# RMS-norm row statistics: square root on ScalarE with the reciprocal moved to VectorE, new handshake semaphores, and a rewritten slot index in the down projection

A Trainium2 kernel in raw Bass, reviewed for correctness before it was run.

## The reference

~~~python
import math
import jax
import jax.numpy as jnp
from jax import lax
import numpy as np
D_MODEL = 1024
BATCH = 1
SEQ = 512
DEPTH = 1
CHUNK = 64
Q_BLOCK = 128
ROPE_THETA = 10000.0
NORM_EPS = 1e-6
DA_HEADS = 4
DA_QK_DIM = 64
DA_V_DIM = 2 * DA_QK_DIM
DA_WIDTH = DA_HEADS * DA_V_DIM
HG_HEADS = 4
HG_DIM = 128
HG_WIDTH = HG_HEADS * HG_DIM
RW_HEADS = 8
RW_DIM = 64
RW_WIDTH = RW_HEADS * RW_DIM
RW_DECAY_LORA = 64
RW_A_LORA = 64
RW_V_LORA = 32
RW_GATE_LORA = 128
RW_GN_EPS = 64e-5
RW_COLS = (RW_WIDTH, RW_WIDTH, RW_WIDTH, RW_DECAY_LORA, RW_A_LORA, RW_GATE_LORA)
RW_SHIFT_WIDTH = sum(RW_COLS)
RW_SPLIT_IDX = tuple(np.cumsum(RW_COLS)[:-1].tolist())
N_BRANCHES = 3
FFN_HIDDEN = -(-8 * D_MODEL // (3 * 256)) * 256
ADA_WIDTH = 6 * D_MODEL
COL_SIZES = (
    2 * DA_HEADS * DA_QK_DIM, 2 * DA_HEADS * DA_QK_DIM, DA_WIDTH,
    HG_WIDTH, HG_WIDTH, HG_WIDTH, HG_WIDTH,
    RW_SHIFT_WIDTH,
    N_BRANCHES * D_MODEL,
)
IN_COLS = sum(COL_SIZES)
SPLIT_IDX = tuple(np.cumsum(COL_SIZES)[:-1].tolist())
kernel_name = "chunk_causal_hybrid_diffattn_hgrn2_rwkv7"
def rms_norm(x, w, eps=NORM_EPS):
    xf = x.astype(jnp.float32)
    y = xf * lax.rsqrt(jnp.mean(xf * xf, axis=-1, keepdims=True) + eps)
    return (y * w.astype(jnp.float32)).astype(x.dtype)
def rope_tables(positions):
    inv_freq = ROPE_THETA ** (-jnp.arange(0, DA_QK_DIM, 2, dtype=jnp.float32) / DA_QK_DIM)
    ang = positions.astype(jnp.float32)[..., None] * inv_freq
    return jnp.cos(ang), jnp.sin(ang)
def apply_rope(x, cos, sin):
    cos = cos[:, :, None, None, :]
    sin = sin[:, :, None, None, :]
    x1, x2 = jnp.split(x, 2, axis=-1)
    return jnp.concatenate([x1 * cos - x2 * sin, x2 * cos + x1 * sin], axis=-1)
def diff_attention(q, k, v, cos, sin, lam_vecs, subln_w, layer_idx):
    Bn, Sn = q.shape[0], q.shape[1]
    q = apply_rope(q.reshape(Bn, Sn, DA_HEADS, 2, DA_QK_DIM).astype(jnp.float32), cos, sin) * (DA_QK_DIM ** -0.5)
    k = apply_rope(k.reshape(Bn, Sn, DA_HEADS, 2, DA_QK_DIM).astype(jnp.float32), cos, sin)
    v = v.reshape(Bn, Sn, DA_HEADS, DA_V_DIM).astype(jnp.float32)
    lam_init = 0.8 - 0.6 * math.exp(-0.3 * layer_idx)
    lv = lam_vecs.astype(jnp.float32)
    lam = jnp.exp(jnp.sum(lv[0] * lv[1])) - jnp.exp(jnp.sum(lv[2] * lv[3])) + lam_init
    outs = []
    for blk in range(Sn // Q_BLOCK):
        start = blk * Q_BLOCK
        end = start + Q_BLOCK
        s = jnp.einsum('bqhme,bkhme->bhmqk', q[:, start:end], k[:, :end])
        q_chunk = (start + jnp.arange(Q_BLOCK)) // CHUNK
        k_chunk = jnp.arange(end) // CHUNK
        allowed = k_chunk[None, :] <= q_chunk[:, None]
        p = jax.nn.softmax(jnp.where(allowed, s, -jnp.inf), axis=-1)
        pd = p[:, :, 0] - lam * p[:, :, 1]
        outs.append(jnp.einsum('bhqk,bkhd->bqhd', pd, v[:, :end]))
    o = jnp.concatenate(outs, axis=1)
    o = rms_norm(o, subln_w) * (1.0 - lam_init)
    return o.reshape(Bn, Sn, DA_WIDTH)
def hgrn2(f_pre, i_in, q_in, g_in, lb, norm_w):
    Bn, Sn = f_pre.shape[0], f_pre.shape[1]
    nc = Sn // CHUNK
    z = f_pre.astype(jnp.float32)
    lb = lb.astype(jnp.float32)
    log_f = jnp.logaddexp(jnp.log(lb), jnp.log1p(-lb) + jax.nn.log_sigmoid(z))
    key = (1.0 - lb) * jax.nn.sigmoid(-z)
    def to_chunks(t):
        return t.astype(jnp.float32).reshape(Bn, nc, CHUNK, HG_HEADS, HG_DIM).transpose(1, 0, 3, 2, 4)
    causal = jnp.tril(jnp.ones((CHUNK, CHUNK), dtype=bool))
    def chunk_step(state, inp):
        qc, kc, vc, lfc = inp
        b = jnp.cumsum(lfc, axis=2)
        rel = jnp.where(causal[:, :, None], b[:, :, :, None, :] - b[:, :, None, :, :], -jnp.inf)
        scores = jnp.einsum('bhqd,bhkd,bhqkd->bhqk', qc, kc, jnp.exp(rel))
        o_intra = jnp.einsum('bhqk,bhkv->bhqv', scores, vc)
        o_inter = jnp.einsum('bhqd,bhdv->bhqv', qc * jnp.exp(b), state)
        b_last = b[:, :, -1:, :]
        new_state = jnp.exp(b_last)[:, :, 0, :, None] * state + jnp.einsum(
            'bhkd,bhkv->bhdv', kc * jnp.exp(b_last - b), vc)
        return new_state, o_intra + o_inter
    s0 = jnp.zeros((Bn, HG_HEADS, HG_DIM, HG_DIM), jnp.float32)
    _, o = lax.scan(chunk_step, s0, (to_chunks(q_in), to_chunks(key), to_chunks(i_in), to_chunks(log_f)))
    o = o.transpose(1, 0, 3, 2, 4).reshape(Bn, Sn, HG_HEADS, HG_DIM)
    g = jax.nn.silu(g_in.astype(jnp.float32)).reshape(Bn, Sn, HG_HEADS, HG_DIM)
    return (rms_norm(o, norm_w) * g).reshape(Bn, Sn, HG_WIDTH)
def rwkv7(u, mu, w0, w2, a0, a2, g2, k_k, k_a, r_k, gn_w, gn_b, v_first, v_res):
    Bn, Sn = u.shape[0], u.shape[1]
    u = u.astype(jnp.float32)
    u_prev = jnp.pad(u, ((0, 0), (1, 0), (0, 0)))[:, :-1]
    u = u + (u_prev - u) * mu
    r, k, v, w_lo, a_lo, g_lo = jnp.split(u, RW_SPLIT_IDX, axis=-1)
    w = -jax.nn.softplus(-(w0 + jnp.tanh(w_lo) @ w2)) - 0.5
    decay = jnp.exp(-jnp.exp(w))
    a = jax.nn.sigmoid(a0 + a_lo @ a2)
    g = jax.nn.sigmoid(g_lo) @ g2
    if v_res is None:
        v_first = v
    else:
        v0, v1, v2 = v_res
        v = v + (v_first - v) * jax.nn.sigmoid(v0 + (v @ v1) @ v2)
    def heads(t):
        return t.reshape(Bn, Sn, RW_HEADS, RW_DIM)
    kk = heads(k * k_k)
    kk = kk * lax.rsqrt(jnp.maximum(jnp.sum(kk * kk, axis=-1, keepdims=True), 1e-24))
    k = k * (1.0 + (a - 1.0) * k_a)
    r_h, k_h, v_h, w_h, a_h = heads(r), heads(k), heads(v), heads(decay), heads(a)
    def step(state, inp):
        r_t, w_t, k_t, v_t, kk_t, a_t = inp
        sa = jnp.einsum('bhvk,bhk->bhv', state, -kk_t)
        state = (state * w_t[:, :, None, :] + sa[..., None] * (kk_t * a_t)[:, :, None, :]
                 + v_t[..., None] * k_t[:, :, None, :])
        return state, jnp.einsum('bhvk,bhk->bhv', state, r_t)
    s0 = jnp.zeros((Bn, RW_HEADS, RW_DIM, RW_DIM), jnp.float32)
    xs = tuple(t.transpose(1, 0, 2, 3) for t in (r_h, w_h, k_h, v_h, kk, a_h))
    _, o = lax.scan(step, s0, xs)
    o = o.transpose(1, 0, 2, 3)
    mean = jnp.mean(o, axis=-1, keepdims=True)
    var = jnp.mean(jnp.square(o - mean), axis=-1, keepdims=True)
    o = (o - mean) * lax.rsqrt(var + RW_GN_EPS) * gn_w.reshape(RW_HEADS, RW_DIM) + gn_b.reshape(RW_HEADS, RW_DIM)
    o = o + jnp.sum(r_h * k_h * r_k, axis=-1, keepdims=True) * v_h
    return o.reshape(Bn, Sn, RW_WIDTH) * g, v_first
def setup_inputs(seed: int = 0) -> dict:
    key = jax.random.key(seed)
    keys = jax.random.split(key, 40)
    counter = [0]
    def nk():
        counter[0] += 1
        return keys[counter[0] - 1]
    def normal(shape, scale):
        return jax.random.normal(nk(), shape, jnp.float32) * scale
    L, D = DEPTH, D_MODEL
    x = normal((BATCH, SEQ, D), 1.0)
    c = normal((BATCH, D), 1.0)
    offset = jax.random.randint(nk(), (BATCH, 1), 0, 1024, dtype=jnp.int32)
    positions = offset + jnp.arange(SEQ, dtype=jnp.int32)[None, :]
    return {
        "x": x,
        "c": c,
        "positions": positions,
        "ada_w": normal((L, D, ADA_WIDTH), 0.5 * D ** -0.5),
        "ada_b": normal((L, ADA_WIDTH), 0.01),
        "norm_mix_w": 1.0 + normal((L, D), 0.05),
        "norm_ffn_w": 1.0 + normal((L, D), 0.05),
        "w_in": normal((L, D, IN_COLS), D ** -0.5),
        "da_lambda": normal((L, 4, DA_QK_DIM), 0.1),
        "da_subln_w": 1.0 + normal((L, DA_V_DIM), 0.05),
        "hg_lb": normal((L, HG_WIDTH), 0.5),
        "hg_norm_w": 1.0 + normal((L, HG_DIM), 0.05),
        "rw_mu": jax.random.uniform(nk(), (L, RW_SHIFT_WIDTH), jnp.float32, 0.0, 1.0),
        "rw_w0": jax.random.uniform(nk(), (L, RW_WIDTH), jnp.float32, -6.0, -1.0),
        "rw_w2": normal((L, RW_DECAY_LORA, RW_WIDTH), RW_DECAY_LORA ** -0.5),
        "rw_a0": normal((L, RW_WIDTH), 0.1),
        "rw_a2": normal((L, RW_A_LORA, RW_WIDTH), RW_A_LORA ** -0.5),
        "rw_g2": normal((L, RW_GATE_LORA, RW_WIDTH), RW_GATE_LORA ** -0.5),
        "rw_k_k": 0.85 + normal((L, RW_WIDTH), 0.05),
        "rw_k_a": 1.0 + normal((L, RW_WIDTH), 0.05),
        "rw_r_k": normal((L, RW_HEADS, RW_DIM), 0.1),
        "rw_gn_w": 1.0 + normal((L, RW_WIDTH), 0.05),
        "rw_gn_b": normal((L, RW_WIDTH), 0.01),
        "rw_v0": normal((L - 1, RW_WIDTH), 0.1),
        "rw_v1": normal((L - 1, RW_WIDTH, RW_V_LORA), RW_WIDTH ** -0.5),
        "rw_v2": normal((L - 1, RW_V_LORA, RW_WIDTH), RW_V_LORA ** -0.5),
        "w_branch_a": normal((L, DA_WIDTH, D), DA_WIDTH ** -0.5),
        "w_branch_b": normal((L, HG_WIDTH, D), HG_WIDTH ** -0.5),
        "w_branch_c": normal((L, RW_WIDTH, D), RW_WIDTH ** -0.5),
        "w_out": normal((L, D, D), D ** -0.5),
        "ffn_w_in": normal((L, D, 2 * FFN_HIDDEN), D ** -0.5),
        "ffn_w_out": normal((L, FFN_HIDDEN, D), FFN_HIDDEN ** -0.5),
        "final_norm_w": 1.0 + normal((D,), 0.05),
    }
def reference(x, c, positions, ada_w, ada_b, norm_mix_w, norm_ffn_w, w_in, da_lambda, da_subln_w,
              hg_lb, hg_norm_w, rw_mu, rw_w0, rw_w2, rw_a0, rw_a2, rw_g2, rw_k_k, rw_k_a, rw_r_k,
              rw_gn_w, rw_gn_b, rw_v0, rw_v1, rw_v2, w_branch_a, w_branch_b, w_branch_c, w_out,
              ffn_w_in, ffn_w_out, final_norm_w):
    dt = x.dtype
    cos, sin = rope_tables(positions)
    lb_all = jnp.cumsum(jax.nn.softmax(hg_lb.astype(jnp.float32), axis=0), axis=0)
    lb_all = lb_all - lb_all[0]
    c_act = jax.nn.silu(c.astype(jnp.float32))
    v_first = None
    for l in range(DEPTH):
        ada = c_act @ ada_w[l].astype(jnp.float32) + ada_b[l].astype(jnp.float32)
        shift1, scale1, gate1, shift2, scale2, gate2 = [t[:, None, :] for t in jnp.split(ada, 6, axis=-1)]
        h = rms_norm(x, norm_mix_w[l]).astype(jnp.float32) * (1.0 + scale1) + shift1
        u = h.astype(dt) @ w_in[l]
        da_q, da_k, da_v, hg_f, hg_i, hg_q, hg_g, rw_u, gates = jnp.split(u, SPLIT_IDX, axis=-1)
        o_a = diff_attention(da_q, da_k, da_v, cos, sin, da_lambda[l], da_subln_w[l], l)
        o_b = hgrn2(hg_f, hg_i, hg_q, hg_g, lb_all[l], hg_norm_w[l])
        v_res = None if l == 0 else (rw_v0[l - 1], rw_v1[l - 1], rw_v2[l - 1])
        o_c, v_first = rwkv7(rw_u, rw_mu[l], rw_w0[l], rw_w2[l], rw_a0[l], rw_a2[l], rw_g2[l],
                             rw_k_k[l], rw_k_a[l], rw_r_k[l], rw_gn_w[l], rw_gn_b[l], v_first, v_res)
        g_a, g_b, g_c = jnp.split(jax.nn.sigmoid(gates.astype(jnp.float32)), N_BRANCHES, axis=-1)
        merged = g_a * (o_a @ w_branch_a[l]) + g_b * (o_b @ w_branch_b[l]) + g_c * (o_c @ w_branch_c[l])
        mix = merged.astype(dt) @ w_out[l]
        x = x + (gate1 * mix).astype(dt)
        h = rms_norm(x, norm_ffn_w[l]).astype(jnp.float32) * (1.0 + scale2) + shift2
        gate_h, up_h = jnp.split(h.astype(dt) @ ffn_w_in[l], 2, axis=-1)
        ffn = (jax.nn.silu(gate_h) * up_h) @ ffn_w_out[l]
        x = x + (gate2 * ffn).astype(dt)
    return rms_norm(x, final_norm_w)
_drawn_inputs = setup_inputs
def setup_inputs(seed=0):
    import zlib
    import numpy as np
    out = dict(_drawn_inputs(seed))
    spreads = {}
    factors = {'ada_b': 4.685,
     'norm_mix_w': 3.206,
     'norm_ffn_w': 11.448,
     'da_lambda': 5.679,
     'da_subln_w': 49.309,
     'hg_norm_w': 29.911,
     'rw_w2': 7.924,
     'rw_a0': 8.0,
     'rw_k_k': 200.0,
     'rw_k_a': 7.813,
     'rw_gn_w': 64.0,
     'rw_gn_b': 200.0}
    for name, (base, spread) in spreads.items():
        noise = np.random.default_rng([zlib.crc32(name.encode()), seed]).standard_normal(out[name].shape)
        drawn = base * np.exp(spread * noise) if base else spread * noise
        out[name] = jnp.asarray(drawn.astype(out[name].dtype))
    for name, factor in factors.items():
        out[name] = (out[name] * factor).astype(out[name].dtype)
    return out
~~~

## The kernel before

This version passed the check below.

Parts that the change does not touch are left out, as marked.

~~~python
from contextlib import ExitStack
import concourse.bass as bass
from concourse import mybir
F32 = mybir.dt.float32
F32R = mybir.dt.float32r
U8 = mybir.dt.uint8
I32 = mybir.dt.int32
ALU = mybir.AluOpType
ACT = mybir.ActivationFunctionType
AX_X = mybir.AxisListType.X
P = 128
D = 1024
T = 512
KC = D // P
TB = T // P
FFN = 2816
EPS = 1e-6
GN_EPS = 64e-5
DECAY = 0.6065306597126334
LAM_INIT = 0.2
TWO_PI = 6.283185307179586
TURN = (6.28125, 0.0019350051879882812, 3.0198680e-07)
ROUND = 12582912.0
LEVELS = 7
DA_Q, DA_K, DA_V, HG_F, HG_I, HG_Q, HG_G, RW_U, GATES = 0, 512, 1024, 1536, 2048, 2560, 3072, 3584, 5376
V_MU, V_W0, V_A0, V_KK, V_KA, V_RK, V_GNW, V_GNB, V_HGN, V_SUB, V_NM, V_NF, V_C, V_ADAB = (
    0, 14, 18, 22, 26, 30, 34, 38, 42, 43, 44, 52, 60, 68)
NVEC = 116
C_ID, C_PERM, C_ONES, C_BLK, C_MASK, C_MA, C_MB, C_LOW = 0, 128, 256, 384, 512, 1024, 1152, 1280
C_FREQ, C_EPS, C_GEPS, C_HPI, C_SEL, C_SELT = 1408, 1409, 1410, 1411, 1412, 1444
NCONST = C_SELT + 512
EARLY = [("rw lora", 4), ("rw kk", 4), ("rw bonus", 4)] + [(("rw sums", n), 4) for n in range(4)]
# ... lines 33 to 35 left out
ADA_AT_BRANCH = ((0, 0), (0, 2), (1, 2), (2, 2), (3, 2))
U_Z, U_HQ, U_HG, U_QK, U_GATES, N_EARLY = 0, 4, 8, 12, 20, 44
# ... lines 38 to 44 left out
FIRST_ADA = (0, 4, 1, 5, 2, 6, 3, 7)
RAW = 3
RING = 2
BANKS = 8
def panel_stream(w_in, ada_w, wbr, w_out, f_in, f_out):
    def stationary(w, col, kc=KC):
        return w.rearrange("(k p) n -> p k n", p=P)[:, 0:kc, col:col + 256]
    def moving(w, half, col):
        return w.rearrange("(k p) n -> p k n", p=P)[:, 4 * half:4 * half + 4, col:col + 512]
    out = [("ada", stationary(ada_w, 256 * n)) for n in FIRST_ADA]
# ... lines 55 to 203 left out
def build(nc, x, ada_w, w_in, wba, wbb, wbc, w_out, f_in, f_out, w2, a2, g2,
# ... lines 205 to 207 left out
    with ExitStack() as ctx:
        def sb(name, shape, dt=F32):
            return ctx.enter_context(nc.sbuf_tensor(name, shape, dt))
# ... lines 211 to 226 left out
        early_out = nc.dram_tensor("early_out", (N_EARLY, P, T), F32, kind="Internal").ap()
# ... lines 228 to 242 left out
        R = at("R", 16, [P, 4, T])
        K = at("K", 24, [P, 4, T])
        V = at("V", 32, [P, 4, T])
        A = at("A", 40, [P, 4, T])
        B = at("B", 48, [P, 4, T])
# ... lines 248 to 256 left out
        SC = [at("sc0", 78, [P, 4, T]), at("sc1", 0, [P, 4, T])]
        X = at("X", 8, [P, 2, T])
        XT = at("XT", 12, [P, 2, T])
        LX = at("LX", 86, [P, 2, T])
        rhs_u = at("rhs_u", 90, [P, 2, 256])
        U = at("U", 92, [P, 2, 256])
        M = at("M", 94, [P, 4, 64])
# ... lines 264 to 267 left out
        Z = at("Z", 40, [P, 4, T])
# ... lines 269 to 275 left out
        ST = at("ST", 80, [P, TB, 4, P])
# ... lines 277 to 299 left out
        h_tmp2 = at("h_tmp2", 32, [P, 2, T])
        hid = at("hid", 16, [P, FFN // P, T])
        d_hi = at("d_hi", 60, [P, 4, T], F32R)
        d_lo = at("d_lo", 68, [P, 4, T], F32R)
# ... lines 304 to 306 left out
        psum = [ctx.enter_context(nc.psum_tensor(f"bank{b}", [P, T], F32)) for b in range(BANKS)]
        bank_full = [ctx.enter_context(nc.semaphore(f"bank{b}_full")) for b in range(BANKS)]
        bank_free = [ctx.enter_context(nc.semaphore(f"bank{b}_free")) for b in range(BANKS)]
        raw_loaded = [ctx.enter_context(nc.semaphore(f"raw{s}_loaded")) for s in range(RAW)]
        def sem(name):
            return ctx.enter_context(nc.semaphore(name))
        s_act_step = sem("act_step")
        s_angles = sem("angles")
        s_c_act = sem("c_act")
        s_constants_in = sem("constants_in")
        s_cos_sin = sem("cos_sin")
        s_d_hi = sem("d_hi")
        s_d_lo = sem("d_lo")
        s_da_hi = sem("da_hi")
        s_da_lo = sem("da_lo")
        s_da_out = sem("da_out")
        s_da_p = sem("da_p")
        s_da_rstd = sem("da_rstd")
        s_da_sq = sem("da_sq")
        s_down_k = sem("down_k")
        s_dve_step = sem("dve_step")
        s_ffn_sig = sem("ffn_sig")
        s_final_rstd = sem("final_rstd")
        s_final_weight_in = sem("final_weight_in")
        s_gate_bias_in = sem("gate_bias_in")
        s_gmul = sem("gmul")
        s_h_hi = sem("h_hi")
        s_h_lo = sem("h_lo")
        s_hg_neg_abs = sem("hg_neg_abs")
        s_hg_e_b = sem("hg_e_b")
        s_hg_e_last = sem("hg_e_last")
        s_hg_e_left = sem("hg_e_left")
        s_hg_e_rel = sem("hg_e_rel")
        s_hg_hi = sem("hg_hi")
        s_hg_k_left = sem("hg_k_left")
        s_hg_key = sem("hg_key")
        s_hg_last = sem("hg_last")
        s_hg_left = sem("hg_left")
# ... lines 345 to 416 left out
        def slot_released(eng, m):
# ... lines 418 to 420 left out
            else:
                eng.wait_ge({"panel used": s_panel_used, "down k": s_down_k}[kind], what)
        def ada_slot(n):
            return (n if n >= 8 else FIRST_ADA.index(n)) % 2
# ... lines 425 to 439 left out
        def blocks(tile):
            return tile[:, :, :].rearrange("p a (b t) -> p (a b) t", t=P)
        ident = cst[:, C_ID:C_ID + P]
        ones = cst[:, C_ONES:C_ONES + P]
        pair_ones = cst[:, C_BLK:C_BLK + P]
        SS, RSTD, OM_MU, OM_KA, BREF, BLAST, FAC, HLAST, MX, RS, LR, NLAM, SUBW, NB, SUM = (
            0, 4, 8, 22, 26, 42, 58, 74, 90, 96, 98, 100, 101, 104, 110)
# ... lines 447 to 452 left out
        def _(sp):
            sp.dma_start(vrow[:, :], vecs).then_inc(s_vectors_in, 16)
            sp.dma_start(cst[:, :], consts).then_inc(s_constants_in, 16)
            for n, (kind, src) in enumerate(panels):
                if n >= RAW:
# ... lines 458 to 513 left out
        def _(act):
# ... lines 515 to 534 left out
                    evicted[0] += 1
                    act.wait_ge(*full("early", u))
                    if u >= 2:
                        act.wait_ge(*spilled(u - 2))
                    do(stage[:, u % 2, :], bank_of("early", u)[:, :], ACT.Copy).then_inc(free_sem("early", u), 1)
                    act.wait_ge(*freed("early", u))
                    act.dma_start(early_out[u], stage[:, u % 2, :]).then_inc(s_spilled[u % 2], 16)
            def norm(k, src, dst):
                for tb in range(TB):
                    if k:
                        act.wait_ge(s_x1_ready, TB + tb + 1)
                    else:
                        act.wait_ge(s_x_in[tb], 16)
                    do(dst[:, tb, :], src[:, tb, :], ACT.Square, accum_out=col(SS + tb)).then_inc(s_act_step, 1)
                    act.wait_ge(s_act_step, up(s_act_step))
                    do(col(RSTD + tb), col(SS + tb), ACT.Ln, scale=1.0 / D, bias=cst[:, C_EPS:C_EPS + 1])\
                        .then_inc(s_act_step, 1)
                    act.wait_ge(s_act_step, up(s_act_step))
                    do(col(RSTD + tb), col(RSTD + tb), ACT.Exp, scale=-0.5).then_inc(s_act_step, 1)
                    act.wait_ge(s_act_step, up(s_act_step))
                    do(dst[:, tb, :], src[:, tb, :], ACT.Copy, scale=col(RSTD + tb)).then_inc(s_normed, 1)
                    act.wait_ge(s_normed, up(s_normed))
                for kc in range(KC):
                    if by_act(k, kc):
                        act.wait_ge(s_gmul, kc // 2 + 1 if k == 0 else 5)
                        act.wait_ge(*full("h", k, kc))
                        if kc >= 2:
                            act.wait_ge(s_h_lo, 8 * k + kc - 1)
                        do(h_ring(k, kc), bank_of("h", k, kc)[:, :], ACT.Identity, scale=gmul[:, k, kc:kc + 1],
                           bias=ada_cols[:, 24 * k + kc:24 * k + kc + 1]).then_inc(free_sem("h", k, kc), 1)
                    act.wait_ge(*freed("h", k, kc))
                    do(hhi[:, kc, :], h_ring(k, kc), ACT.Copy).then_inc(s_h_hi, 1)
                    act.wait_ge(s_h_hi, up(s_h_hi))
            act.wait_ge(*freed("vectors"))
            do(ca[:, :], vc[:, V_C:V_C + KC], ACT.Silu).then_inc(s_c_act, 1)
# ... lines 570 to 573 left out
            for n in range(7):
                split_hi()
                for b in (2 * n, 2 * n + 1):
                    act.wait_ge(*full("rw", b))
                    ps = bank_of("rw", b)
                    if b >= 2:
                        act.wait_ge(*freed("rw", b - 2))
                    elif b == 0:
                        act.wait_ge(s_u_prev_zero, 1)
                    do(u_prev[:, b % 2, 1:T + 1], ps[:, :], ACT.Copy, scale=vc[:, V_MU + b:V_MU + b + 1])\
                        .then_inc(s_rw_prev, 1)
                    act.wait_ge(s_rw_prev, up(s_rw_prev))
# ... lines 586 to 591 left out
            for c in range(4):
                act.wait_ge(*full("rw w", c))
                ps = bank_of("rw w", c)
                do(decay[:, c, :], ps[:, :], ACT.Sigmoid, bias=vc[:, V_W0 + c:V_W0 + c + 1]).then_inc(free_sem("rw w", c), 1)
                act.wait_ge(*freed("rw w", c))
            act.wait_ge(s_rw_k_k, 4)
            for c in range(4):
                act.wait_ge(*full("rw a", c))
                ps = bank_of("rw a", c)
                do(B[:, c, :], ps[:, :], ACT.Sigmoid, bias=vc[:, V_A0 + c:V_A0 + c + 1]).then_inc(free_sem("rw a", c), 1)
                act.wait_ge(*freed("rw a", c))
            early("rw kk")
# ... lines 604 to 611 left out
            act.wait_ge(s_rw_sums, 1)
            do(tmp[:, :, :], cum[:, :, :], ACT.Exp, scale=-DECAY).then_inc(s_rw_e_r, 1)
            act.wait_ge(s_rw_e_r, up(s_rw_e_r))
            do(decay[:, :, :], decay[:, :, :], ACT.Exp, scale=-DECAY).then_inc(s_rw_e_a, 1)
            act.wait_ge(s_rw_e_a, up(s_rw_e_a))
            early(("rw sums", 2))
            do(cum[:, :, :], cum[:, :, :], ACT.Exp, scale=DECAY).then_inc(s_rw_e_bk, 1)
            act.wait_ge(s_rw_e_bk, up(s_rw_e_bk))
            do(blk16(FAC), blk16(FAC), ACT.Exp, scale=-DECAY).then_inc(s_rw_factor, 1)
            act.wait_ge(s_rw_factor, up(s_rw_factor))
            early(("rw sums", 3))
            act.wait_ge(s_rw_state, 1)
            for c in range(TB):
# ... lines 625 to 630 left out
                for g in range(2):
                    act.wait_ge(*full("rw n", c, g))
                    ps = bank_of("rw n", c, g)
                    do(LX[:, g, :], ps[:, :], ACT.Copy, scale=-1.0).then_inc(free_sem("rw n", c, g), 1)
                    act.wait_ge(*freed("rw n", c, g))
                early(("rw x", c))
# ... lines 637 to 642 left out
                for what, dst in (("rw r", rhs_u), ("rw u", U)):
                    for g in range(2):
                        act.wait_ge(*full(what, c, g))
                        ps = bank_of(what, c, g)
                        do(dst[:, g, :], ps[:, 0:256], ACT.Copy, scale=-1.0 if dst is rhs_u else 1.0)\
                            .then_inc(free_sem(what, c, g), 1)
                        act.wait_ge(*freed(what, c, g))
# ... lines 650 to 662 left out
            for c in range(4):
# ... lines 664 to 667 left out
                act.wait_ge(*freed("rw var", c))
            do(epi[:, :, :], epi[:, :, :], ACT.Exp, scale=-0.5).then_inc(s_rw_rstd, 1)
            act.wait_ge(s_rw_rstd, up(s_rw_rstd))
            early("rw g")
# ... lines 672 to 683 left out
            act.wait_ge(s_hg_neg_abs, 1)
            do(q_lev[:, :, :], Hk[:, :, :], ACT.Exp).then_inc(s_act_step, 1)
            act.wait_ge(s_act_step, up(s_act_step))
            do(q_lev[:, :, :], q_lev[:, :, :], ACT.Ln, bias=1.0).then_inc(s_hg_ln, 1)
            act.wait_ge(s_hg_ln, up(s_hg_ln))
            early("hg z")
            act.wait_ge(s_hg_ls_less_z, 1)
            do(Hk[:, :, :], Hk[:, :, :], ACT.Exp).then_inc(s_hg_key, 1)
            act.wait_ge(s_hg_key, up(s_hg_key))
            act.wait_ge(s_hg_in, 16)
            do(Hg[:, :, :], Hg[:, :, :], ACT.Silu).then_inc(s_hg_silu, 1)
            act.wait_ge(s_hg_silu, up(s_hg_silu))
            act.wait_ge(s_hg_last, 1)
            do(blk16(HLAST), blk16(HLAST), ACT.Exp).then_inc(s_hg_e_last, 1)
            act.wait_ge(s_hg_e_last, up(s_hg_e_last))
            for i in range(LEVELS):
                act.wait_ge(s_hg_rel, i + 1)
                do(Z[:, :, :], Z[:, :, :], ACT.Abs).then_inc(s_act_step, 1)
                act.wait_ge(s_act_step, up(s_act_step))
                do(Z[:, :, :], Z[:, :, :], ACT.Exp, scale=-1.0).then_inc(s_hg_e_rel, 1)
                act.wait_ge(s_hg_e_rel, up(s_hg_e_rel))
                early(("hg sc", i + 1))
            act.wait_ge(s_hg_lev, LEVELS)
            do(Z[:, :, :], Hb[:, :, :], ACT.Exp).then_inc(s_hg_e_b, 1)
            act.wait_ge(s_hg_e_b, up(s_hg_e_b))
            early("hg left")
            act.wait_ge(s_hg_left, 1)
            do(Z[:, :, :], Z[:, :, :], ACT.Exp, scale=-1.0).then_inc(s_hg_e_left, 1)
            act.wait_ge(s_hg_e_left, up(s_hg_e_left))
            for c in range(TB):
# ... lines 714 to 725 left out
            for h in range(4):
                act.wait_ge(*full("hg ss", h))
                ps = bank_of("hg ss", h)
                do(Z[:, h, :], ps[:, :], ACT.Ln, scale=1.0 / P, bias=cst[:, C_EPS:C_EPS + 1])\
                    .then_inc(free_sem("hg ss", h), 1)
                act.wait_ge(*freed("hg ss", h))
            do(Z[:, :, :], Z[:, :, :], ACT.Exp, scale=-0.5).then_inc(s_hg_rstd, 1)
            act.wait_ge(s_hg_rstd, up(s_hg_rstd))
            act.wait_ge(s_hg_out, 4)
# ... lines 735 to 743 left out
            act.wait_ge(s_lam_dot, 2)
            do(col(LR, 2), col(LR, 2), ACT.Exp).then_inc(s_lam_exp, 1)
            act.wait_ge(s_lam_exp, up(s_lam_exp))
            split_hi()
# ... lines 748 to 752 left out
            for t_ in range(4 * TB + 4):
                n = (t_ % TB + 1) * P
                if t_ < 4 * TB:
                    for m in range(2):
# ... lines 757 to 759 left out
                        ps = bank_of("da s", t_, m)
                        do(prob[:, t_ % 3, m, 0:n], ps[:, 0:n], ACT.Exp, scale=0.125, bias=col(NB + 2 * (t_ % 3) + m),
                           accum_out=col(SUM + 2 * (t_ % 3) + m)).then_inc(free_sem("da s", t_, m), 1)
                        act.wait_ge(*freed("da s", t_, m))
# ... lines 764 to 769 left out
                h = t_ // 4 - 1
                if h >= 0 and t_ % 4 == 1:
                    if h:
                        act.wait_ge(s_da_lo, h)
# ... lines 774 to 778 left out
                    act.wait_ge(s_da_sq, up(s_da_sq))
                elif h >= 0 and t_ % 4 == 2:
                    act.wait_ge(*full("da ss", h))
                    ps = bank_of("da ss", h)
                    do(att2[:, :], ps[:, :], ACT.Ln, scale=1.0 / P, bias=cst[:, C_EPS:C_EPS + 1])\
                        .then_inc(free_sem("da ss", h), 1)
                    act.wait_ge(*freed("da ss", h))
                    do(att2[:, :], att2[:, :], ACT.Exp, scale=-0.5).then_inc(s_da_rstd, 1)
                    act.wait_ge(s_da_rstd, up(s_da_rstd))
                elif h >= 0 and t_ % 4 == 3:
                    act.wait_ge(s_da_out, h + 1)
                    do(oa_hi[:, h, :], att[:, :], ACT.Copy).then_inc(s_da_hi, 1)
# ... lines 791 to 804 left out
            norm(1, x1, x1_norm)
            for j in range(FFN // 256):
                for which in range(2):
                    split_hi()
                    if which == 0:
                        for m in range(2):
# ... lines 811 to 813 left out
                                act.wait_ge(*freed("ffn", j - 1, 1, m))
                            do(f_tmp[:, m, :], ps[:, :], ACT.Sigmoid).then_inc(s_ffn_sig, 1)
                            act.wait_ge(s_ffn_sig, up(s_ffn_sig))
            for j in range(FFN // 256):
                for k in range(2):
                    kk = 2 * j + k
                    if kk >= 4:
                        act.wait_ge(s_down_k, kk - 3)
                    do(d_hi[:, kk % 4, :], hid[:, kk, :], ACT.Copy).then_inc(s_d_hi, 1)
                    act.wait_ge(s_d_hi, up(s_d_hi))
                split_hi()
            for tb in range(TB):
                act.wait_ge(s_x2_ready, 2 * tb + 2)
                do(y[:, tb, :], x1[:, tb, :], ACT.Square, accum_out=col(SS + tb)).then_inc(s_act_step, 1)
                act.wait_ge(s_act_step, up(s_act_step))
                do(col(RSTD + tb), col(SS + tb), ACT.Ln, scale=1.0 / D, bias=cst[:, C_EPS:C_EPS + 1])\
                    .then_inc(s_act_step, 1)
                act.wait_ge(s_act_step, up(s_act_step))
                do(col(RSTD + tb), col(RSTD + tb), ACT.Exp, scale=-0.5).then_inc(s_final_rstd, 1)
                act.wait_ge(s_final_rstd, up(s_final_rstd))
            assert split_next[0] >= len(weights), (split_next, len(weights))
        @block.vector
        def _(dve):
            v = nc.vector
            stream_next, split_next, taken = [0], [0], [0]
            def tt(out_, a, b, op):
                return v.tensor_tensor(out_, a, b, op)
            def stt(out_, a, s_, b, op0, op1):
                return v.scalar_tensor_tensor(out=out_, in0=a, scalar=s_, in1=b, op0=op0, op1=op1)
            def ts(out_, a, s1, op0, s2=None, op1=None):
                if op1 is None:
                    return v.tensor_scalar(out_, a, s1, None, op0)
                return v.tensor_scalar(out_, a, s1, s2, op0, op1)
            def ada_sum(n, i):
                src = loaded(dve, i).rearrange("p (k n) -> p k n", k=KC)
# ... lines 849 to 874 left out
            def take_panel():
# ... lines 876 to 879 left out
                i = weights[m]
                src = loaded(dve, i)
                dve.wait_ge(s_panel_hi, m + 1)
                n = src.shape[1]
                tt(wlo[:, m % RING, 0:n], src, whi[:, m % RING, 0:n].bitcast(F32), ALU.subtract)\
                    .then_inc(s_panel_taken, 1)
                dve.wait_ge(s_panel_taken, up(s_panel_taken))
                if i + 1 < len(panels) and panels[i + 1][0] == "ada":
                    ada_sum(8 + taken[0], i + 1)
                    taken[0] += 1
            def early(place):
                k = filled(place)
                first, end_ = region(place)
                while split_next[0] < 7 + 1 + (2 if first else 0) + min(k // 4 + 1, end_ // 4):
                    take_panel()
            def norm_scale(k, first, last):
                weight = V_NF if k else V_NM
                stt(gmul[:, k, first:last], ada_cols[:, 24 * k + 8 + first:24 * k + 8 + last], 1.0,
                    vc[:, weight + first:weight + last], ALU.add, ALU.mult).then_inc(s_gmul, 1)
                dve.wait_ge(s_gmul, up(s_gmul))
            def scaled_block(k, kc):
                if kc < KC and not by_act(k, kc):
                    dve.wait_ge(*full("h", k, kc))
                    if kc >= 2:
                        dve.wait_ge(s_h_hi, 8 * k + kc - 1)
                    ts(h_ring(k, kc), bank_of("h", k, kc)[:, :], gmul[:, k, kc:kc + 1], ALU.mult,
                       ada_cols[:, 24 * k + kc:24 * k + kc + 1], ALU.add).then_inc(free_sem("h", k, kc), 1)
                    dve.wait_ge(*freed("h", k, kc))
            def low_block(k, kc):
                dve.wait_ge(s_h_hi, 8 * k + kc + 1)
                tt(hlo[:, kc, :], h_ring(k, kc), hhi[:, kc, :].bitcast(F32), ALU.subtract).then_inc(s_h_lo, 1)
# ... lines 911 to 915 left out
            ts(col(OM_MU, 14), vc[:, V_MU:V_MU + 14], -1.0, ALU.mult, 1.0, ALU.add).then_inc(s_dve_step, 1)
            dve.wait_ge(s_dve_step, up(s_dve_step))
            ts(col(OM_KA, 4), vc[:, V_KA:V_KA + 4], -1.0, ALU.mult, 1.0, ALU.add).then_inc(s_dve_step, 1)
            dve.wait_ge(s_dve_step, up(s_dve_step))
            ts(col(SUBW), vc[:, V_SUB:V_SUB + 1], 1.0 - LAM_INIT, ALU.mult).then_inc(s_dve_step, 1)
            dve.wait_ge(s_dve_step, up(s_dve_step))
            v.memset(u_prev[:, :, 0:1], 0.0).then_inc(s_u_prev_zero, 1)
            dve.wait_ge(s_u_prev_zero, up(s_u_prev_zero))
            dve.wait_ge(s_c_act, 1)
            for q in range(4):
                for half in range(2):
                    i = 2 * q + half
                    ada_sum(FIRST_ADA[i], i)
                    if i:
                        ada_out(FIRST_ADA[i - 1])
                    if q and half == 0:
                        norm_scale(0, 2 * q - 2, 2 * q)
                    elif q:
                        low_block(0, 2 * q - 2)
                        low_block(0, 2 * q - 1)
            ada_out(7)
            norm_scale(0, 6, 8)
            low_block(0, 6)
            low_block(0, 7)
            take_panel()
            dve.wait_ge(s_masks, 1)
            for n in range(7):
                take_panel()
                for b in (2 * n, 2 * n + 1):
                    dve.wait_ge(s_rw_prev, b + 1)
                    ps = bank_of("rw", b)
                    dst = (R[:, b, :] if b < 4 else K[:, b - 4, :] if b < 8 else V[:, b - 8, :] if b < 12
                           else lora_in[:, :] if b == 12 else gate_lo[:, :])
# ... lines 949 to 962 left out
            dve.wait_ge(s_rw_norm, 1)
            v.reciprocal(tmp[:, :, :], tmp[:, :, :]).then_inc(s_dve_step, 1)
            dve.wait_ge(s_dve_step, up(s_dve_step))
            tt(A[:, :, :], A[:, :, :], tmp[:, :, :], ALU.mult).then_inc(s_dve_step, 1)
# ... lines 967 to 1027 left out
            for c in range(TB):
                early(("rw tok", c))
                for g in range(2):
                    for hl in range(4):
                        dve.wait_ge(*full("rw sc", c, g, hl))
                        ps = bank_of("rw sc", c, g, hl)
                        tt(SC[g][:, hl, :], ps[:, :], cst[:, C_MASK:C_MASK + T], ALU.mult).then_inc(free_sem("rw sc", c, g, hl), 1)
                        dve.wait_ge(*freed("rw sc", c, g, hl))
                for g in range(2):
# ... lines 1037 to 1204 left out
            dve.wait_ge(s_dve_step, up(s_dve_step))
            ts(ang[:, 2, :], ang[:, 2, :], cst[:, C_FREQ:C_FREQ + 1], ALU.mult).then_inc(s_dve_step, 1)
            dve.wait_ge(s_dve_step, up(s_dve_step))
            for x_ in (1, 0):
# ... lines 1209 to 1249 left out
            for t_ in range(4 * TB + 4):
# ... lines 1251 to 1258 left out
                if 1 <= t_ <= 4 * TB:
                    n, r = ((t_ - 1) % TB + 1) * P, (t_ - 1) % 3
                    dve.wait_ge(*freed("da s", t_ - 1, 0))
                    dve.wait_ge(*freed("da s", t_ - 1, 1))
                    v.reciprocal(col(RS, 2), col(SUM + 2 * r, 2)).then_inc(s_dve_step, 1)
                    dve.wait_ge(s_dve_step, up(s_dve_step))
                    tt(col(LR), col(RS + 1), col(NLAM), ALU.mult).then_inc(s_dve_step, 1)
# ... lines 1266 to 1271 left out
                h = t_ // 4 - 1
                if h >= 0 and t_ % 4 == 2:
                    dve.wait_ge(s_da_rstd, h + 1)
                    stt(att[:, :], att[:, :], col(SUBW), att2[:, :], ALU.mult, ALU.mult).then_inc(s_da_out, 1)
                    dve.wait_ge(s_da_out, up(s_da_out))
                elif h >= 0 and t_ % 4 == 3:
                    dve.wait_ge(s_da_hi, h + 1)
                    tt(oa_lo[:, h, :], att[:, :], oa_hi[:, h, :].bitcast(F32), ALU.subtract).then_inc(s_da_lo, 1)
# ... lines 1280 to 1299 left out
                    tt(mg_lo[:, 2 * j + m, :], mg[:, m, :], mg_hi[:, 2 * j + m, :].bitcast(F32), ALU.subtract)\
                        .then_inc(s_merged, 1)
                    dve.wait_ge(s_merged, up(s_merged))
            for n in range(4):
                take_panel()
            dve.wait_ge(s_x_again, 16)
            for n in range(2):
                for tb in range(TB):
                    dve.wait_ge(*full("out", n, tb))
                    ps = bank_of("out", n, tb)
                    cols_ = slice(n * T, n * T + T)
                    tt(mg[:, 0, :], gate_row[:, 0, cols_], ps[:, :], ALU.mult).then_inc(free_sem("out", n, tb), 1)
                    dve.wait_ge(*freed("out", n, tb))
                    tt(x1[:, tb, cols_], x1[:, tb, cols_], mg[:, 0, :], ALU.add).then_inc(s_x1_ready, 1)
                    dve.wait_ge(s_x1_ready, up(s_x1_ready))
            norm_scale(1, 0, KC)
            for kc in range(KC):
                scaled_block(1, kc + 1)
                low_block(1, kc)
            for j in range(FFN // 256):
                take_panel()
                take_panel()
                for m in range(2):
                    dve.wait_ge(s_ffn_sig, 2 * j + m + 1)
                    tt(f_tmp[:, m, :], f_tmp[:, m, :], bank_of("ffn", j, 0, m)[:, :], ALU.mult)\
                        .then_inc(free_sem("ffn", j, 0, m), 1)
                    dve.wait_ge(*freed("ffn", j, 0, m))
                    dve.wait_ge(*full("ffn", j, 1, m))
                    ps = bank_of("ffn", j, 1, m)
                    tt(hid[:, 2 * j + m, :], f_tmp[:, m, :], ps[:, :], ALU.mult).then_inc(free_sem("ffn", j, 1, m), 1)
                    dve.wait_ge(*freed("ffn", j, 1, m))
                if j < 4:
                    ada_out(20 + j)
            for j in range(FFN // 256):
                for k in range(2):
                    kk = 2 * j + k
                    dve.wait_ge(s_d_hi, kk + 1)
                    tt(d_lo[:, kk % 4, :], hid[:, kk, :], d_hi[:, kk % 4, :].bitcast(F32), ALU.subtract)\
                        .then_inc(s_d_lo, 1)
                    dve.wait_ge(s_d_lo, up(s_d_lo))
                take_panel()
            dve.wait_ge(s_final_weight_in, 16)
            for tb in range(TB):
                for n in range(2):
                    dve.wait_ge(*full("down", tb, n))
                    ps = bank_of("down", tb, n)
                    cols_ = slice(n * T, n * T + T)
                    tt(f_tmp[:, n, :], gate_row[:, 1, cols_], ps[:, :], ALU.mult).then_inc(free_sem("down", tb, n), 1)
                    dve.wait_ge(*freed("down", tb, n))
                    tt(x1[:, tb, cols_], x1[:, tb, cols_], f_tmp[:, n, :], ALU.add).then_inc(s_x2_ready, 1)
                    dve.wait_ge(s_x2_ready, up(s_x2_ready))
                dve.wait_ge(s_final_rstd, tb + 1)
                stt(y[:, tb, :], x1[:, tb, :], col(RSTD + tb), final_row[:, :], ALU.mult, ALU.mult)\
                    .then_inc(s_y_ready, 1)
                dve.wait_ge(s_y_ready, up(s_y_ready))
        @block.tensor
        def _(pe):
            t = nc.tensor
            started = [0] * BANKS
            m_next = [0]
            ada_next = [8]
            ada_at = [i for i, (kind, _) in enumerate(panels) if kind == "ada"]
            def begin(*use):
                bank, k = plan.of[use]
                assert k == started[bank], use
                started[bank] += 1
                if k:
# ... lines 1367 to 1390 left out
            def moving_units(xs, uses, between=None):
                tiles = [begin(*u) for u in uses]
                for half in range(2):
                    slot = next_panel()
                    for tb, ps in enumerate(tiles):
                        for k in range(4):
                            kk, cols_ = 4 * half + k, slice(T * k, T * k + T)
                            toks = slice(tb * P, tb * P + P)
                            last = split3(ps[:, :], (xs[0][:, kk, toks], xs[1][:, kk, toks]),
                                          (whi[:, slot, cols_], wlo[:, slot, cols_]), kk == 0, kk == KC - 1)
                        if half:
                            end(last, *uses[tb])
                    if not half:
                        last.then_inc(s_panel_used, 1)
                        if between:
# ... lines 1406 to 1428 left out
            def early(place):
                k0 = filled(place)
                for k_ in range(k0, k0 + dict(EARLY)[place]):
                    u, half = k_ // 2, k_ % 2
                    if k_ % 4 == 0:
                        early_slot[0] = next_panel()
                    if half == 0:
                        begin("early", u)
                    ps, slot = bank_of("early", u), early_slot[0]
                    for k in range(4 * half, 4 * half + 4):
                        at_ = slice(256 * k + P * (u % 2), 256 * k + P * (u % 2) + P)
                        last = split3(ps[:, :], (whi[:, slot, at_], wlo[:, slot, at_]),
                                      (hhi[:, k, :], hlo[:, k, :]), k == 0, k == KC - 1)
                    if half:
                        end(last, "early", u)
            h_in = (hhi, hlo)
            pe.wait_ge(s_vectors_in, 16)
            pe.wait_ge(s_constants_in, 16)
            ps = begin("vectors")
            end(t.transpose(ps[:, 0:NVEC], vrow[:, :], cst[0:NVEC, C_ID:C_ID + NVEC]), "vectors")
            for q in range(4):
                ada(q)
# ... lines 1451 to 1622 left out
            def rotated(ns):
                for n in ns:
                    pe.wait_ge(s_qk_in, 16)
                    ps = begin("da rot", n)
                    end(mm(ps[:, :], cst[:, C_PERM:C_PERM + P], qk[:, n // 4, n % 4, :]), "da rot", n)
            moving_units(h_in, [("da v", tb) for tb in range(TB)], between=lambda: rotated(range(4)))
            rotated(range(4, 8))
# ... lines 1630 to 1632 left out
            def scores(t_):
                h, i = divmod(t_, TB)
                n = (i + 1) * P
                for m in range(2):
                    rows = slice(64 * m, 64 * m + 64)
                    ps = begin("da s", t_, m)
                    mm(ps[:, 0:n], qk[rows, 0, h, i * P:i * P + P], qk[rows, 1, h, 0:n], True, False)
                    end(mm(ps[:, n - P:n], cst[rows, C_MA:C_MA + P], cst[rows, C_MB:C_MB + P], False, True),
                        "da s", t_, m)
            scores(0)
            scores(1)
            for t_ in range(4 * TB + 3):
                if t_ >= 6 and t_ % 4 == 2:
                    pe.wait_ge(s_da_sq, (t_ - 6) // 4 + 1)
                    ps = begin("da ss", (t_ - 6) // 4)
# ... lines 1648 to 1678 left out
            transposes(1, x1_norm, range(KC))
            for j in range(FFN // 256):
                for which in range(2):
                    slot = next_panel()
                    for m in range(2):
                        stationary_unit(slot, m, h_in, KC, "ffn", j, which, m, h_from=None if j or which or m else KC)
                    if which == 0 and j < 4:
                        late_ada()
            tiles = [[begin("down", tb, n) for n in range(2)] for tb in range(TB)]
            def down(slot, kk, tb, n):
                toks, col0 = slice(tb * P, tb * P + P), D * (kk % 2) + T * n
                return split3(tiles[tb][n][:, :], (d_hi[:, kk % 4, toks], d_lo[:, kk % 4, toks]),
                              (whi[:, slot, col0:col0 + T], wlo[:, slot, col0:col0 + T]), kk == 0, kk == FFN // P - 1)
            for kk in range(FFN // P - 4):
                if kk % 2 == 0:
                    slot = next_panel()
                pe.wait_ge(s_d_lo, kk + 1)
                for tb in range(TB):
                    for n in range(2):
                        last = down(slot, kk, tb, n)
                last.then_inc(s_down_k, 1)
            slots = [next_panel(), next_panel()]
            pe.wait_ge(s_d_lo, FFN // P)
            for tb in range(TB):
                for n in range(2):
                    for kk in range(FFN // P - 4, FFN // P):
                        last = down(slots[(kk // 2) % 2 ^ (FFN // P // 2) % 2], kk, tb, n)
                    end(last, "down", tb, n)
def constants():
    import numpy as np
    c = np.zeros((P, NCONST), np.float32)
    i = np.arange(P)
    c[:, C_ID:C_ID + P] = np.eye(P)
    for p in range(P):
        if p % 64 < 32:
            c[p + 32, C_PERM + p] = -1.0
        else:
            c[p - 32, C_PERM + p] = 1.0
    c[:, C_ONES:C_ONES + P] = 1.0
    c[:, C_BLK:C_BLK + P] = i[:, None] // 64 == i[None, :] // 64
    strict, incl = i[:, None] < i[None, :], i[:, None] <= i[None, :]
    for n, part in enumerate((-1.0 * strict, incl, strict, incl)):
# ... lines 1721 to 1724 left out
    c[:, C_FREQ] = np.float32(10000.0) ** (-(2 * (i % 32)).astype(np.float32) / np.float32(64))
    c[:, C_EPS], c[:, C_GEPS], c[:, C_HPI] = EPS, GN_EPS, TWO_PI / 4
    for b in range(4):
        c[:, C_SEL + 8 * b + 2 * b] = i < 64
# ... lines 1729 to 1739 left out
def kernel(**inputs):
# ... lines 1741 to 1758 left out
    aps = [nc.dram_tensor(f"in_{k}", v.shape, mybir.dt.from_np(v.dtype), kind="ExternalInput").ap()
           for k, v in arrays.items()]
    aps.append(nc.dram_tensor("out_x", (T, D), F32, kind="ExternalOutput").ap())
# ... lines 1762 to 1765 left out
~~~

## The change

The three RMS norms computed 1/rms on ScalarE as Ln followed by Exp(-0.5·). The new version has ScalarE take a Sqrt of the mean square plus eps, and VectorE invert the `[P, 1]` column in place through a helper `row_rstd`. Two semaphores, `s_rms` and `s_rstd`, carry the column across and back, and `s_final_rstd` goes away. The panel-slot expression for the last four contraction blocks of the down projection is also rewritten in a plainer form.

~~~diff
--- before.py
+++ after.py
@@ -325,9 +325,10 @@
         s_da_sq = sem("da_sq")
         s_down_k = sem("down_k")
         s_dve_step = sem("dve_step")
         s_ffn_sig = sem("ffn_sig")
-        s_final_rstd = sem("final_rstd")
+        s_rms = sem("rms")
+        s_rstd = sem("rstd")
         s_final_weight_in = sem("final_weight_in")
         s_gate_bias_in = sem("gate_bias_in")
         s_gmul = sem("gmul")
         s_h_hi = sem("h_hi")
@@ -546,13 +547,12 @@
                     else:
                         act.wait_ge(s_x_in[tb], 16)
                     do(dst[:, tb, :], src[:, tb, :], ACT.Square, accum_out=col(SS + tb)).then_inc(s_act_step, 1)
                     act.wait_ge(s_act_step, up(s_act_step))
-                    do(col(RSTD + tb), col(SS + tb), ACT.Ln, scale=1.0 / D, bias=cst[:, C_EPS:C_EPS + 1])\
-                        .then_inc(s_act_step, 1)
-                    act.wait_ge(s_act_step, up(s_act_step))
-                    do(col(RSTD + tb), col(RSTD + tb), ACT.Exp, scale=-0.5).then_inc(s_act_step, 1)
-                    act.wait_ge(s_act_step, up(s_act_step))
+                    do(col(RSTD + tb), col(SS + tb), ACT.Sqrt, scale=1.0 / D, bias=cst[:, C_EPS:C_EPS + 1])\
+                        .then_inc(s_rms, 1)
+                    act.wait_ge(s_rms, up(s_rms))
+                    act.wait_ge(s_rstd, TB * k + tb + 1)
                     do(dst[:, tb, :], src[:, tb, :], ACT.Copy, scale=col(RSTD + tb)).then_inc(s_normed, 1)
                     act.wait_ge(s_normed, up(s_normed))
                 for kc in range(KC):
                     if by_act(k, kc):
@@ -825,13 +825,11 @@
             for tb in range(TB):
                 act.wait_ge(s_x2_ready, 2 * tb + 2)
                 do(y[:, tb, :], x1[:, tb, :], ACT.Square, accum_out=col(SS + tb)).then_inc(s_act_step, 1)
                 act.wait_ge(s_act_step, up(s_act_step))
-                do(col(RSTD + tb), col(SS + tb), ACT.Ln, scale=1.0 / D, bias=cst[:, C_EPS:C_EPS + 1])\
-                    .then_inc(s_act_step, 1)
-                act.wait_ge(s_act_step, up(s_act_step))
-                do(col(RSTD + tb), col(RSTD + tb), ACT.Exp, scale=-0.5).then_inc(s_final_rstd, 1)
-                act.wait_ge(s_final_rstd, up(s_final_rstd))
+                do(col(RSTD + tb), col(SS + tb), ACT.Sqrt, scale=1.0 / D, bias=cst[:, C_EPS:C_EPS + 1])\
+                    .then_inc(s_rms, 1)
+                act.wait_ge(s_rms, up(s_rms))
             assert split_next[0] >= len(weights), (split_next, len(weights))
         @block.vector
         def _(dve):
             v = nc.vector
@@ -891,8 +889,12 @@
                 k = filled(place)
                 first, end_ = region(place)
                 while split_next[0] < 7 + 1 + (2 if first else 0) + min(k // 4 + 1, end_ // 4):
                     take_panel()
+            def row_rstd(k, tb):
+                dve.wait_ge(s_rms, TB * k + tb + 1)
+                v.reciprocal(col(RSTD + tb), col(RSTD + tb)).then_inc(s_rstd, 1)
+                dve.wait_ge(s_rstd, up(s_rstd))
             def norm_scale(k, first, last):
                 weight = V_NF if k else V_NM
                 stt(gmul[:, k, first:last], ada_cols[:, 24 * k + 8 + first:24 * k + 8 + last], 1.0,
                     vc[:, weight + first:weight + last], ALU.add, ALU.mult).then_inc(s_gmul, 1)
@@ -927,11 +929,14 @@
                     i = 2 * q + half
                     ada_sum(FIRST_ADA[i], i)
                     if i:
                         ada_out(FIRST_ADA[i - 1])
-                    if q and half == 0:
+                    if q == 0:
+                        row_rstd(0, 2 * half)
+                        row_rstd(0, 2 * half + 1)
+                    elif half == 0:
                         norm_scale(0, 2 * q - 2, 2 * q)
-                    elif q:
+                    else:
                         low_block(0, 2 * q - 2)
                         low_block(0, 2 * q - 1)
             ada_out(7)
             norm_scale(0, 6, 8)
@@ -1311,8 +1316,10 @@
                     tt(mg[:, 0, :], gate_row[:, 0, cols_], ps[:, :], ALU.mult).then_inc(free_sem("out", n, tb), 1)
                     dve.wait_ge(*freed("out", n, tb))
                     tt(x1[:, tb, cols_], x1[:, tb, cols_], mg[:, 0, :], ALU.add).then_inc(s_x1_ready, 1)
                     dve.wait_ge(s_x1_ready, up(s_x1_ready))
+                    if n:
+                        row_rstd(1, tb)
             norm_scale(1, 0, KC)
             for kc in range(KC):
                 scaled_block(1, kc + 1)
                 low_block(1, kc)
@@ -1347,9 +1354,9 @@
                     tt(f_tmp[:, n, :], gate_row[:, 1, cols_], ps[:, :], ALU.mult).then_inc(free_sem("down", tb, n), 1)
                     dve.wait_ge(*freed("down", tb, n))
                     tt(x1[:, tb, cols_], x1[:, tb, cols_], f_tmp[:, n, :], ALU.add).then_inc(s_x2_ready, 1)
                     dve.wait_ge(s_x2_ready, up(s_x2_ready))
-                dve.wait_ge(s_final_rstd, tb + 1)
+                row_rstd(2, tb)
                 stt(y[:, tb, :], x1[:, tb, :], col(RSTD + tb), final_row[:, :], ALU.mult, ALU.mult)\
                     .then_inc(s_y_ready, 1)
                 dve.wait_ge(s_y_ready, up(s_y_ready))
         @block.tensor
@@ -1701,9 +1708,9 @@
             pe.wait_ge(s_d_lo, FFN // P)
             for tb in range(TB):
                 for n in range(2):
                     for kk in range(FFN // P - 4, FFN // P):
-                        last = down(slots[(kk // 2) % 2 ^ (FFN // P // 2) % 2], kk, tb, n)
+                        last = down(slots[(kk - (FFN // P - 4)) // 2], kk, tb, n)
                     end(last, "down", tb, n)
 def constants():
     import numpy as np
     c = np.zeros((P, NCONST), np.float32)
~~~

## The check

The check is the build for the chip, then a run in the instruction-level simulator with its race detector on. The run must end, and the outputs must be finite and agree with the reference within bounds. The ways it can end:

A. it passes
B. a data race: two accesses to the same memory (SBUF, PSUM or DRAM) that nothing orders, a PSUM bank conflict among them
C. a semaphore race: a wait that different increments can meet, or an increment or clear that is not ordered with a wait and can change what the wait sees
D. deadlock or hang: instructions wait on each other for ever, whether the build finds the cycle, the simulator stops, or the run times out
E. NaN or inf turns up in an output or on the way
F. wrong values: finite, but they differ from the reference by more than the check allows
G. a read of memory that was never written or still holds another tile's data, or an access out of bounds
H. the build refuses the kernel: no space, an operand or instruction that the hardware rules do not allow, or a check of the builder such as low-precision accumulation
I. the chip stops the program with an error

## The review, before the run

**Counts.** ScalarE raises `s_rms` once per row block: 4 in `norm(0)`, 4 in `norm(1)`, 4 in the final loop, 12 in all. `row_rstd(k, tb)` waits for `TB * k + tb + 1`, so 1..4, 5..8 and 9..12 in the same order.

VectorE raises `s_rstd` 12 times, once per call. ScalarE waits for `TB * k + tb + 1` with k = 0 and 1, that is 1..8. In the final norm it does not need the result back. Each semaphore has one incrementing engine, which waits for its own increment before the next, so no wait can be met by a different increment.

**The column `col(RSTD + tb)`.** ScalarE's Sqrt writes it and VectorE inverts it after `dve.wait_ge(s_rms, ...)`. ScalarE's scaled Copy reads it after the `s_rstd` wait.
- The next Sqrt into the column comes one norm later, behind `act.wait_ge(s_normed, up(s_normed))`.
- In the final norm the reader is the VectorE `stt`, behind `dve.wait_ge(s_rstd, up(s_rstd))`.
- ScalarE's next trip works on columns `SS + tb + 1` and `RSTD + tb + 1`, which are different bytes.
- `y[:, tb, :]` is scratch for Square and then the `stt` destination. The `s_rms` wait follows the awaited Square, so the two are ordered.

**Rewritten branch in the first loop.** For q ≥ 1, `elif half == 0` / `else` reproduces the old `norm_scale` and `low_block` calls. For q = 0 the old code did nothing. Now all four `row_rstd(0, ...)` calls run there, two per half.

**Deadlock, first norm.** This place deserves the least trust. VectorE now blocks after `ada_sum(FIRST_ADA[0], 0)` until ScalarE has taken the root for row blocks 0 and 1. It blocks after `ada_sum` 1 and `ada_out` for blocks 2 and 3.

ScalarE needs `s_x_in[tb]`, and the x load is not shown. With `RAW = 3`, panel 3 needs `ada_sum` 0, panel 4 needs `ada_sum` 1 and panel 5 needs `ada_sum` 2. A cycle would need x[0] or x[1] queued behind panel 4, or x[2] or x[3] behind panel 5. Loading x up front, or one block beside each of the first four panels, is safe.

The old code already needed the norm's whole row-block loop by `low_block(0, 0)` after panel index 3. So the row-block loop of `norm(0)` cannot sit behind anything VectorE does later than that. TensorE's transposes follow the norm's row-block loop, and that loop waits directly on nothing from TensorE.

**Deadlock, second norm.** `row_rstd(1, tb)` follows the `s_x1_ready` increment at n = 1, which brings the count to TB + tb + 1. That is exactly what ScalarE waits for. All four `take_panel()` calls come before the "out" loop, and the output bank is freed before the stall, so TensorE is not held.

**Deadlock, final norm.** `s_x2_ready` stands at 2·tb + 2 when VectorE waits. ScalarE needs that value and nothing else from VectorE.

**`s_act_step`.** Its total falls by two per row block of `norm` and by one per row block of the final loop. Every visible wait on it is ScalarE's own through `up`, so the numbers follow.

**Slot index.** FFN // P = 22, so kk runs 18..21. The old form gives 1^1 = 0 for 18 and 19, and 0^1 = 1 for 20 and 21. The new form gives 0, 0, 1, 1, the same slots.

**Numerics.** 1/sqrt(ss/1024 + 1e-6) is the same function. The argument is at least eps, so there is no division by zero and no NaN. The Trainium skill's ScalarE page measures Sqrt at 58 ULP at most over [1, 2), several parts in a million, and recommends a VectorE reciprocal over the table Reciprocal and Rsqrt.

**Build.** Sqrt takes the same scale immediate and `[P, 1]` bias as the Ln did. In-place `v.reciprocal` is already used on `tmp`. The net cost is one semaphore; the visible declarations leave room. Alternating Sqrt with other table sets costs time only.

Chances: A 90, B 1.5, C 1, D 4.5, E 0.5, F 1, G 0.5, H 0.8, I 0.2.

Forecast: A

## The result

The version passed the check.

## Which parts matter

Each of these was run through the same check:

- the change without its part at lines 550 to 554 (from `do(col(RSTD + tb), col(SS + tb), ACT.Ln, scale=1.0 / D, bias=cst[:, C_`) of the kernel before: deadlocked ("DeadlockException: Deadlock detected! / simulate(): machine quiescent with 41 timeline(s) still parked — deadlock: /   core 0 I-132: parked on SemWait { wait: SyncWait { sync_type: semaphore, id: 172, ant_name: Some("panel_taken"), wait_mode: sem_ge_imm, wait_value: Some(2), wait_reg: None }, receive_overhead_ns: 0 }")

## Why

The version passed. One partial run is shown. It takes ScalarE's half of the handshake out of `norm`, and by the reading below it stops in the first norm.

**The handshake counts.** Each row block of `norm` and of the final loop raises `s_rms` once, and `row_rstd` waits for `TB * k + tb + 1`. The three norms therefore use 1..4, 5..8 and 9..12. Each semaphore has one raising engine, which waits for each of its own increments.

The left-out run kept the old Ln/Exp pair in `norm`, so neither `norm(0)` nor `norm(1)` could raise `s_rms`. In code order, VectorE reaches `row_rstd(0, 0)` in trip q = 0, half = 0. That is before any `norm_scale(0, ...)` and before its first `take_panel()`.

The only `s_rms` increments left are ScalarE's in the final loop. They stand behind `act.wait_ge(s_x2_ready, 2 * tb + 2)`, which VectorE satisfies only near its end. VectorE thus waits for ScalarE's last loop, and that loop waits for VectorE.

The tool printed one waiter, on `panel_taken` with value 2. `s_panel_taken` reaches 2 only with `ada_sum` 1, past the point where VectorE stands, which agrees with this reading. The message does not say which engine owns that waiter.

**The column `col(RSTD + tb)`.** Sqrt writes it, and the reciprocal follows behind `dve.wait_ge(s_rms, TB * k + tb + 1)`. ScalarE's scaled Copy follows behind `act.wait_ge(s_rstd, TB * k + tb + 1)`. In the final norm the reader is the VectorE `stt`, behind `dve.wait_ge(s_rstd, up(s_rstd))`.

If the `TB * k` were dropped from the ScalarE wait, `norm(1)` would pass on the first norm's increments. The Copy could then read the column before or during the inversion (not run).

**Position in the first norm.** The calls stand at q = 0, ahead of `low_block(0, 0)` at q = 1. That block waits for `s_h_hi`, which ScalarE raises only after its whole row loop. Moving the calls behind it would make the row loop wait for `s_rstd` while VectorE waits for `s_h_hi` (not run).

**Position in the second norm.** `if n:` puts `row_rstd(1, tb)` after the increment that brings `s_x1_ready` to TB + tb + 1. ScalarE waits for exactly that count. Called at n = 0, VectorE would wait for `s_rms` at 5 while ScalarE waited for `s_x1_ready` at 5, which VectorE raises later (not run).

**Position in the final norm.** `row_rstd(2, tb)` follows both column halves, so `s_x2_ready` stands at 2·tb + 2.

**Slot index.** With FFN // P = 22, kk runs 18..21. The old form gives 0, 0, 1, 1 and the new form gives the same. `(kk // 2) % 2` alone would give 1, 1, 0, 0 and read the wrong weights (not run).

**Numbers.** The square root's argument is a mean square plus 1e-6, so the reciprocal never sees zero. The result agreed with the reference within the bounds.

**Not settled.** The left-out part removes the `s_rms` increment and the `s_rstd` wait together, so the wait was not tested alone. The order of the x loads stands in lines left out above. The pass covers that order for this build, and nothing shown says how much margin it has.

## On a chip

The Trainium skill's ScalarE page gives Sqrt a generation budget of 65536 ULP and a measured maximum of 58 ULP only over [1,2), so the accuracy of 1/rms over this kernel's range is left for a run on a chip. Nothing shown says whether the simulator reproduces the chip's Sqrt table or its reciprocal bit for bit.

## The review in hindsight

The forecast of A was right. The deciding step was the deadlock section, which asked for each norm what VectorE still owed when it stopped in `row_rstd`. It set `s_x1_ready` at TB + tb + 1 and `s_x2_ready` at 2·tb + 2 against ScalarE's waits, and the review's first section had counted `s_rms` as 1..4, 5..8 and 9..12. The left-out run supports the emphasis: removing the ScalarE half of the handshake from `norm` gave a deadlock.

The review named the first norm as the place of least trust and stated the condition on the x loads that the visible lines could not close. The 4.5 kept for D was a fair price for that.

One real weakness is in the numerics. It quoted the measured 58 ULP for Sqrt over [1, 2) and left out the 65536 ULP budget, without asking whether the mean squares stay in that range. Its support for accuracy was therefore narrower than it read, although the check agreed.

## What to carry to other kernels

When one step of a chain moves to another engine, both halves of the handshake have to change together: in the run above, keeping the consumer's wait without the producer's increment deadlocked. Count the increments over every call of the shared helper. At each new wait, list what the waiting engine still has to raise and check that the other engine needs none of it, directly or through a third engine or a load queue, before its own increment. For a value taken from an activation table, compare the input range with the range in which its error was measured.
